# A change to a kernel

A Trainium2 kernel in Tile for eight cores. Each change is traced through the code before it is run; then its result is given, and at the end why.

## The inputs

From the reference program:

~~~python
D_MODEL = 2048
BATCH = 1
SEQ = 256
DEPTH = 1
CHUNK = 64
HEAD_DIM = 64
N_HEADS_SWA = 16
N_KV_SWA = 4
N_HEADS_FOX = 16
WINDOW = 128
WINDOW_CHUNKS = WINDOW // CHUNK
Q_BLOCK = 128
ROPE_THETA = 10000.0
D_FF = 5632
CONV_W = 3
EPS = 1e-5
NEG_INF = -1e30
MIX_WIDTH = (N_HEADS_SWA + N_HEADS_FOX) * HEAD_DIM
SWA_Q = N_HEADS_SWA * HEAD_DIM
SWA_KV = N_KV_SWA * HEAD_DIM
FOX_W = N_HEADS_FOX * HEAD_DIM
IN_SPLITS = (SWA_Q, SWA_KV, SWA_KV, FOX_W, FOX_W, FOX_W, N_HEADS_FOX)
IN_WIDTH = SWA_Q + 2 * SWA_KV + 3 * FOX_W + N_HEADS_FOX
kernel_name = "hymba_swa_sink_fox_convffn"
_drawn_inputs = setup_float32
def setup_float32(seed: int = 0) -> dict:
    key = jax.random.key(0)
    ks = jax.random.split(key, 14)
    f32 = jnp.float32
    x = jax.random.normal(ks[0], (BATCH, SEQ, D_MODEL), f32)
    norm_mix = 1.0 + 0.02 * jax.random.normal(ks[1], (DEPTH, D_MODEL), f32)
    w_in = jax.random.normal(ks[2], (DEPTH, D_MODEL, IN_WIDTH), f32) * D_MODEL ** -0.5
    sinks = 0.5 * jax.random.normal(ks[3], (DEPTH, N_HEADS_SWA), f32)
    b_f = jax.random.uniform(ks[4], (DEPTH, N_HEADS_FOX), f32, 1.0, 5.0)
    w_o = jax.random.normal(ks[5], (DEPTH, MIX_WIDTH, D_MODEL), f32) * MIX_WIDTH ** -0.5
    norm_ffn = 1.0 + 0.02 * jax.random.normal(ks[6], (DEPTH, D_MODEL), f32)
    w_up = jax.random.normal(ks[7], (DEPTH, D_MODEL, 2 * D_FF), f32) * D_MODEL ** -0.5
    conv_w = jax.random.normal(ks[8], (DEPTH, CONV_W, 2 * D_FF), f32) * CONV_W ** -0.5
    conv_b = 0.01 * jax.random.normal(ks[9], (DEPTH, 2 * D_FF), f32)
    w_down = jax.random.normal(ks[10], (DEPTH, D_FF, D_MODEL), f32) * D_FF ** -0.5
    norm_final = 1.0 + 0.02 * jax.random.normal(ks[11], (D_MODEL,), f32)
    return {"x": x, "norm_mix": norm_mix, "w_in": w_in, "sinks": sinks, "b_f": b_f,
            "w_o": w_o, "norm_ffn": norm_ffn, "w_up": w_up, "conv_w": conv_w,
            "conv_b": conv_b, "w_down": w_down, "norm_final": norm_final}
def setup_float32(seed=0):
    import zlib
    import numpy as np
    out = dict(_drawn_inputs(seed))
    spreads = {}
    factors = {'norm_mix': 5.78, 'sinks': 8.0, 'norm_ffn': 3.85, 'conv_b': 8.0, 'norm_final': 2.909}
    for name, (base, spread) in spreads.items():
        noise = np.random.default_rng([zlib.crc32(name.encode()), seed]).standard_normal(out[name].shape)
        drawn = base * np.exp(spread * noise) if base else spread * noise
        out[name] = __import__('jax').numpy.asarray(drawn.astype(out[name].dtype))
    for name, factor in factors.items():
        out[name] = (out[name] * factor).astype(out[name].dtype)
    return out
def setup_inputs():
    return {k: jnp.asarray(v).astype(jnp.bfloat16) for k, v in setup_float32(0).items()}
~~~

## The kernel

This version passes the check below.

~~~python
import numpy as np
import ml_dtypes
from concourse import mybir, bass
ALU = mybir.AluOpType
ACTF = mybir.ActivationFunctionType
BF = mybir.dt.bfloat16
HF = mybir.dt.float16
F32 = mybir.dt.float32
G8 = [list(range(8))]
def input_shard_spec():
    m = ("core_a", "core_b", "hbm")
    return {"w_o": (None, None, m), "w_down": (None, None, m)}
def _tables():
    bf = ml_dtypes.bfloat16
    t = np.arange(256)
    cb = np.zeros((128, 128 + 384), np.float32)
    cb[:, :128] = np.eye(128)
    k = np.arange(128)[:, None]
    cb[:, 128:384] = (k <= t[None]) / 256.0
    cb[:, 384:512] = (k <= np.arange(128)[None]) / 256.0
    mask = np.zeros((2, 128, 384), np.float32)
    for ty in range(2):
        for qb, (c0, n) in enumerate(((0, 128), (128, 256))):
            q = np.arange(128)[:, None] + 128 * qb
            kk = np.arange(n)[None]
            if ty == 0:
                d = q // 64 - kk // 64
                ok = (d >= 0) & (d <= 1)
            else:
                ok = kk <= q
            mask[ty, :, c0:c0 + n] = np.where(ok, 0.0, -1e31)
    inv = (1.0 / (np.float32(10000.0) ** (np.arange(32, dtype=np.float32) * np.float32(2.0 / 64)))).astype(np.float32)
    ang = t.astype(np.float32)[:, None] * inv[None]
    tf = np.zeros((2, 128, 196), np.float32)
    tf[:, 68:72, 195] = -1.0
    for tb in range(2):
        a = ang[tb * 128:tb * 128 + 128]
        tf[0, :, tb * 96:tb * 96 + 32] = np.cos(a)
        tf[0, :, tb * 96 + 32:tb * 96 + 64] = -np.sin(a)
        tf[0, :, tb * 96 + 64:tb * 96 + 96] = np.sin(a)
        tf[1, :, tb * 96:tb * 96 + 32] = 1.0
    tf[0, :, 192] = -1.0
    tf[1, :, 193] = 1e30
    tf[1, :, 194] = 1.0
    sel = np.zeros((8, 4, 256), np.float16)
    for part in range(2):
        for h in range(4):
            sel[4 * part + h, h, :] = 2048.0
    return cb.astype(bf), mask.astype(bf), tf, sel, np.eye(128, dtype=np.float16)
def kernel(tc, ins, outs):
    nc = tc.nc
    out = outs[0]
    cbn, maskn, tfn, seln, id16n = _tables()
    cb_d = nc.inline_tensor(cbn)
    mask_d = nc.inline_tensor(maskn)
    tf_d = nc.inline_tensor(tfn)
    sel_d = nc.inline_tensor(seln)
    id16_d = nc.inline_tensor(id16n)
    V, A, P, T, S = nc.vector, nc.scalar, nc.gpsimd, nc.tensor, nc.sync
    LNEXP = "natural_log_exp_and_others"
    SYNC = mybir.DependencyInfo(mybir.DependencyClass.Sync, mybir.DependencyReason.DATA)
    with (
        tc.sbuf_pool(name="sbuf", bufs=1) as pool,
        tc.tile_pool(name="ps", bufs=8, space=bass.MemoryType.PSUM) as psp,
    ):
        def bank(shape, dtype=F32):
            n = 1
            for s in shape[1:]:
                n *= s
            w = 2048 // (4 if dtype == F32 else 2)
            t = psp.tile([128, w], dtype, name="bk", tag="bk")
            ap = t[0:shape[0], 0:n]
            if len(shape) == 3:
                ap = ap.rearrange("p (a b) -> p a b", a=shape[1])
            return ap
        def sb(shape, dtype, name, tag=None, bufs=1):
            if tag is None:
                return pool.tile(shape, dtype, name=name)
            return pool.tile(shape, dtype, name=name, tag=tag, bufs=bufs)
        def load(dst, src, eng=S, after=None):
            d = eng.dma_start(out=dst, in_=src)
            if after is not None:
                tc.add_manual_dep(d.ins, after.ins.name, SYNC, reason="exchange first")
            return d
        names = [("mix", [128, 2, 8, 2, 128], HF), ("h2", [128, 2, 8, 2, 128], BF),
                 ("ss0", [8, 128], F32), ("ss1", [8, 128], F32)]
        names += [(f"g{b}", [128 if b < 5 else 64, 8, 256], BF) for b in range(6)]
        names += [("y0", [128, 8, 129], F32), ("y1", [128, 8, 65], F32), ("y2", [128, 8, 65], F32)]
        E = {n: sb(s, d, "x_" + n) for n, s, d in names}
        with (
            tc.manual_schedule(),
            tc.collective(replica_groups=G8, shared_outs=[E[n][:] for n, _, _ in names], sems=15) as cc,
        ):
            nsem = [0]
            def send(dst, src, repeat):
                sem = cc.sems[nsem[0]]
                nsem[0] += 1
                inc = cc.remote_dma_broadcast_einops(dst, src, remote_sem=sem, repeat=repeat)
                cc.wait_inc(sem, inc, acquire=[dst])
                return cc.last_trigger
            xs = [sb([128, 2048], BF, "xs0", "xs0"), sb([128, 2048], BF, "xs1", "xs1")]
            cb = sb([128, 512], BF, "cb")
            nmr = sb([16, 128], BF, "nmr")
            id16 = sb([128, 128], HF, "id16")
            qa = [sb([72, 4, 128], HF, f"qa{tb}") for tb in range(2)]
            ka = [sb([72, 4, 128], HF, f"ka{tb}") for tb in range(2)]
            xv = ins["x"][0].rearrange("(b p) d -> p b d", p=128)
            load(xs[0][:, 0:1024], xv[:, 0, 0:1024])
            load(cb[:, 0:128], cb_d[:, 0:128], A)
            load(nmr[:], ins["norm_mix"][0].rearrange("(k p) -> k p", p=128), A)
            load(xs[0][:, 1024:2048], xv[:, 0, 1024:2048])
            A.preload_act_table_set(LNEXP)
            load(xs[1][:], xv[:, 1, :])
            pid = nc.partition_id()
            ty = pid // 4
            p4 = pid % 4
            def hsel(h):
                return (p4 + ty * (h + 4 - p4)) % 4
            wi = ins["w_in"][0].rearrange("(k p) n -> p k n", p=128)
            wk = sb([128, 4160], BF, "wk", "w0")[:].rearrange("p (k f) -> p k f", f=260)
            wq = sb([128, 4160], BF, "wq", "w1")[:, 0:4096].rearrange("p (k f) -> p k f", f=256)
            wv = sb([128, 4160], BF, "wv", "w2")[:, 0:4096].rearrange("p (k f) -> p k f", f=256)
            koff = 1024 + ty * (256 * pid + 512)
            qoff = 256 * pid + 512 * ty
            voff = 1280 + ty * (256 * pid + 1280)
            tf = sb([128, 196], F32, "tf")
            mask = sb([128, 384], BF, "mask")
            bfb = sb([128, 4], BF, "bfb")
            snk = sb([128, 4], BF, "snk")
            load(wk[:, 0:8, 0:256], wi[:, 0:8, bass.ds(koff, 256)])
            load(wk[:, 8:16, 0:256], wi[:, 8:16, bass.ds(koff, 256)])
            load(wk[:, :, 256:260], wi[:, :, bass.ds(4608 + 4 * p4, 4)])
            load(bfb[:], ins["b_f"][0:1, bass.ds(4 * p4, 4)].to_broadcast([128, 4]))
            load(tf[:], tf_d[bass.ds(ty, 1), :, :].rearrange("a p f -> (a p) f"))
            load(wq[:, 0:8, :], wi[:, 0:8, bass.ds(qoff, 256)])
            load(id16[:], id16_d[:, :])
            load(cb[:, 128:512], cb_d[:, 128:512])
            load(wq[:, 8:16, :], wi[:, 8:16, bass.ds(qoff, 256)])
            load(wv[:, 0:8, :], wi[:, 0:8, bass.ds(voff, 256)])
            load(snk[:], ins["sinks"][0:1, bass.ds(4 * p4, 4)].to_broadcast([128, 4]))
            for tb in range(2):
                load(qa[tb][64:72, :, :], sel_d[:, :, 0:128])
            load(mask[:], mask_d[bass.ds(ty, 1), :, :].rearrange("a p f -> (a p) f"))
            load(wv[:, 8:16, :], wi[:, 8:16, bass.ds(voff, 256)])
            wo = sb([128, 16, 256], BF, "wo")
            xo = sb([128, 2, 256], BF, "xo")
            nfr = sb([2, 128], BF, "nfr")
            wu = [sb([128, 16, 768], BF, "wug"), sb([128, 16, 704], BF, "wuv")]
            wuv = ins["w_up"][0].rearrange("(k p) n -> p k n", p=128)
            def load_up(a, k0, k1, c0, c1, after=None):
                load(wu[a][:, k0:k1, c0:c1], wuv[:, k0:k1, bass.ds(704 * pid + 5632 * a + c0, c1 - c0)], after=after)
            cr = sb([11, 4, 128], BF, "cr")
            cw = ins["conv_w"][0]
            cbv = ins["conv_b"]
            def load_conv(a):
                o = 704 * pid + 5632 * a
                load(cr[5 * a:5 * a + 5, 0:3, :], cw[:, bass.ds(o, 640)].rearrange("j (b p) -> b j p", p=128), P)
                load(cr[10:11, 0:3, 64 * a:64 * a + 64], cw[:, bass.ds(o + 640, 64)].unsqueeze(0), P)
                load(cr[5 * a:5 * a + 5, 3, :], cbv[0, bass.ds(o, 640)].rearrange("(b p) -> b p", p=128), P)
                load(cr[10:11, 3, 64 * a:64 * a + 64], cbv[0:1, bass.ds(o + 640, 64)], P)
            load(wo[:, 0:8, :], ins["w_o"][0].rearrange("(k p) n -> p k n", p=128)[:, 0:8, :])
            load(xo[:], xv[:, :, bass.ds(256 * pid, 256)])
            load(nfr[:], ins["norm_ffn"][0, bass.ds(256 * pid, 256)].rearrange("(k p) -> k p", p=128))
            load(wo[:, 8:16, :], ins["w_o"][0].rearrange("(k p) n -> p k n", p=128)[:, 8:16, :])
            load_up(0, 0, 8, 0, 256)
            load_up(0, 8, 16, 0, 256)
            load_up(1, 0, 8, 0, 256)
            load_up(1, 8, 16, 0, 256)
            ident = cb[:, 0:128]
            eps = sb([128, 1], F32, "eps")
            V.memset(eps[:], 1e-5)
            ones1 = sb([128, 1], BF, "ones1")
            V.memset(ones1[:], 1.0)
            ones8 = sb([8, 128], F32, "ones8")
            V.memset(ones8[:], 1.0)
            ut = [sb([128, 258], F32, f"ut{i}") for i in range(3)]
            for u in ut:
                V.memset(u[:, 0:2], 0.0)
            trif = sb([128, 384], F32, "trif")
            wrm = sb([128, 512], BF, "wrm")
            V.memset(wrm[:], 0.0)
            def warm(n, w=512):
                d = bank([128, 512])
                for _ in range(n):
                    T.matmul(d[:, 0:w], lhsT=wrm[:, 0:128], rhs=wrm[:, 0:w], start=True, stop=True)
            gT = sb([128, 16], F32, "gT")
            xT = [sb([128, 16, 128], HF, f"xT{tb}") for tb in range(2)]
            corr = [sb([128, 1], F32, f"corr{tb}") for tb in range(2)]
            junkA = sb([128, 1024], BF, "junkA")
            junkV = sb([128, 1024], BF, "junkV")
            diag = [sb([128, 128], BF, f"diag{tb}") for tb in range(2)]
            ssq = [sb([128, 3], F32, f"ssq{tb}") for tb in range(2)]
            st = [sb([128, 6], F32, f"st{tb}") for tb in range(2)]
            def squares(tb):
                x = xs[tb]
                A.activation(out=junkA[:], in_=x[:, 0:1024], func=ACTF.Square, accum_out=ssq[tb][:, 0:1])
                V.scalar_tensor_tensor(out=junkV[:, 0:640], in0=x[:, 1024:1664], scalar=1.0, in1=x[:, 1024:1664], op0=ALU.mult, op1=ALU.mult, accum_out=ssq[tb][:, 1:2])
                A.activation(out=junkA[:, 0:384], in_=x[:, 1664:2048], func=ACTF.Square, accum_out=ssq[tb][:, 2:3])
            def rstd(tb):
                q = ssq[tb]
                V.scalar_tensor_tensor(out=st[tb][:, 0:1], in0=q[:, 0:1], scalar=q[:, 1:2], in1=q[:, 2:3], op0=ALU.add, op1=ALU.add)
                A.activation(out=st[tb][:, 1:2], in_=st[tb][:, 0:1], func=ACTF.Ln, scale=1.0 / 2048, bias=eps[:])
                A.activation(out=st[tb][:, 2:3], in_=st[tb][:, 1:2], func=ACTF.Exp, scale=-0.5)
            def mkdiag(tb):
                V.tensor_scalar(out=diag[tb][:], in0=ident, scalar1=st[tb][:, 2:3], scalar2=None, op0=ALU.mult)
                rb = sb([128, 1], BF, f"rb{tb}")
                P.tensor_copy(out=rb[:], in_=st[tb][:, 2:3])
                P.tensor_copy(out=st[tb][:, 3:4], in_=rb[:])
            def corrs(tb):
                V.reciprocal(out=st[tb][:, 4:5], in_=st[tb][:, 3:4])
                V.tensor_tensor(out=corr[tb][:], in0=st[tb][:, 4:5], in1=st[tb][:, 2:3], op=ALU.mult)
            def xmm(tb, kq):
                pt = bank([128, 4, 128])
                for i in range(4):
                    kb = 4 * kq + i
                    T.matmul(pt[:, i, :], lhsT=xs[tb][:, 128 * kb:128 * kb + 128], rhs=diag[tb][:], start=True, stop=True)
                return pt
            def xevac(tb, kq, pt, eng):
                if eng is V:
                    V.tensor_tensor(out=xT[tb][:, 4 * kq:4 * kq + 4, :], in0=pt, in1=gT[:, 4 * kq:4 * kq + 4].unsqueeze(2).to_broadcast([128, 4, 128]), op=ALU.mult)
                else:
                    for i in range(4):
                        kb = 4 * kq + i
                        A.activation(out=xT[tb][:, kb, :], in_=pt[:, i, :], func=ACTF.Copy, scale=gT[:, kb:kb + 1])
            def project(ps, w, n, tb, k0=0, k1=16):
                for kb in range(k0, k1):
                    T.matmul(ps, lhsT=xT[tb][:, kb, :], rhs=w[:, kb, 0:n], start=(kb == 0), stop=(kb == 15))
            def rope(ps, tb):
                p4d = ps[:, 0:256].rearrange("p (h t f) -> p h t f", h=4, t=2)
                c = corr[tb][:]
                t1 = sb([128, 256], F32, "t1", "t1", 2)
                t2 = sb([128, 256], F32, "t2", "t2", 2)
                t2v = t2[:].rearrange("p (h t f) -> p h t f", h=4, t=2)
                o = 96 * tb
                V.scalar_tensor_tensor(out=t1[:].rearrange("p (g f) -> p g f", f=32), in0=ps[:, 0:256].rearrange("p (g f) -> p g f", f=32), scalar=c,
                                       in1=tf[:, o:o + 32].unsqueeze(1).to_broadcast([128, 8, 32]), op0=ALU.mult, op1=ALU.mult)
                for t in range(2):
                    V.scalar_tensor_tensor(out=t2v[:, :, t, :], in0=p4d[:, :, 1 - t, :], scalar=c,
                                           in1=tf[:, o + 32 + 32 * t:o + 64 + 32 * t].unsqueeze(1).to_broadcast([128, 4, 32]), op0=ALU.mult, op1=ALU.mult)
                return t1, t2
            k16 = [sb([128, 256], HF, f"k16{tb}") for tb in range(2)]
            q16 = [sb([128, 256], HF, f"q16{tb}") for tb in range(2)]
            v16 = [sb([128, 256], HF, f"v16{tb}") for tb in range(2)]
            z = sb([128, 2, 4, 4], F32, "z")
            nl = sb([128, 2, 8], F32, "nl")
            def kpost(ps, tb):
                V.scalar_tensor_tensor(out=z[:, tb, 0, :], in0=ps[:, 256:260], scalar=corr[tb][:], in1=bfb[:], op0=ALU.mult, op1=ALU.add)
                t1, t2 = rope(ps, tb)
                for h in range(4):
                    P.tensor_tensor(out=k16[tb][:, 64 * h:64 * h + 64], in0=t1[:, bass.ds(64 * hsel(h), 64)], in1=t2[:, bass.ds(64 * hsel(h), 64)], op=ALU.add)
            def qpost(ps, tb):
                t1, t2 = rope(ps, tb)
                V.tensor_tensor(out=q16[tb][:], in0=t1[:], in1=t2[:], op=ALU.add)
            def vpost(ps, tb):
                vn = sb([128, 256], HF, f"vn{tb}")
                A.activation(out=vn[:], in_=ps, func=ACTF.Copy, scale=corr[tb][:])
                for h in range(4):
                    P.tensor_copy(out=v16[tb][:, 64 * h:64 * h + 64], in_=vn[:, bass.ds(64 * hsel(h), 64)])
            def headT(src, dst, eng):
                ps = bank([64, 512], HF)
                for h in range(4):
                    T.transpose(ps[:, 128 * h:128 * h + 128], src[:, 64 * h:64 * h + 64], id16[:])
                d = dst[0:64, :, :].rearrange("p h f -> p (h f)")
                if eng is A:
                    A.activation(out=d, in_=ps, func=ACTF.Copy)
                else:
                    V.tensor_copy(out=d, in_=ps)
            ns = sb([128, 4], F32, "ns")
            neg = [sb([128, 4, 129], F32, "neg0"), sb([128, 4, 257], F32, "neg1")]
            pe = [sb([128, 4, 129], HF, "pe0"), sb([128, 4, 257], HF, "pe1")]
            pn = [sb([128, 4, 128], HF, "pn0"), sb([128, 4, 256], HF, "pn1")]
            pT = [sb([128, 4, 128], HF, "pT0"), sb([128, 4, 256], HF, "pT1")]
            mx = [sb([128, 4], F32, f"mx{qb}") for qb in range(2)]
            den = [sb([128, 4], F32, f"den{qb}") for qb in range(2)]
            rc = [sb([128, 4], F32, f"rc{qb}") for qb in range(2)]
            mixs = [sb([128, 2, 128], HF, f"mixs{qb}") for qb in range(2)]
            def scores(qb):
                res = []
                for h in range(4):
                    if qb == 0 or h % 2 == 0:
                        if qb == 0:
                            s4 = bank([128, 4, 128]) if h == 0 else s4
                        else:
                            s4 = bank([128, 2, 256])
                    s = s4[:, h if qb == 0 else h % 2, :]
                    for t in range(qb + 1):
                        T.matmul(s[:, 128 * t:128 * t + 128], lhsT=qa[qb][:, h, :], rhs=ka[t][:, h, :], start=True, stop=True)
                    res.append(s)
                return res
            def smax(qb, h, s):
                n = 128 * (qb + 1)
                c0 = 128 * qb
                V.tensor_tensor_reduce(out=neg[qb][:, h, 0:n], in0=s, in1=mask[:, c0:c0 + n], scale=-0.125, scalar=ns[:, h:h + 1], op0=ALU.add, op1=ALU.min, accum_out=mx[qb][:, h:h + 1])
                A.activation(out=pe[qb][:, h, :], in_=neg[qb][:, h, :], func=ACTF.Exp, scale=-1.0, bias=mx[qb][:, h:h + 1], accum_out=den[qb][:, h:h + 1])
            def norm(qb, h):
                n = 128 * (qb + 1)
                V.reciprocal(out=rc[qb][:, h:h + 1], in_=den[qb][:, h:h + 1])
                V.tensor_scalar(out=pn[qb][:, h, :], in0=pe[qb][:, h, 0:n], scalar1=rc[qb][:, h:h + 1], scalar2=None, op0=ALU.mult)
            def ptrans(qb, h):
                n = 128 * (qb + 1)
                tp = bank([128, n], HF)
                for t in range(qb + 1):
                    T.transpose(tp[:, 128 * t:128 * t + 128], pn[qb][:, h, 128 * t:128 * t + 128], id16[:])
                A.activation(out=pT[qb][:, h, :], in_=tp, func=ACTF.Copy)
            def pv(qb, h, om):
                r0 = 64 * (h % 2)
                for t in range(qb + 1):
                    T.matmul(om[r0:r0 + 64, :], lhsT=v16[t][:, 64 * h:64 * h + 64], rhs=pT[qb][:, h, 128 * t:128 * t + 128], start=(t == 0), stop=(t == qb))
            nfT = sb([128, 2], F32, "nfT")
            x1b = sb([128, 2, 256], BF, "x1b")
            h2s = [sb([128, 2, 128], BF, f"h2s{tb}") for tb in range(2)]
            sq = sb([128, 2, 128], BF, "sq", "sq", 2)
            rbc = sb([128, 2, 128], F32, "rbc")
            def residual(tb):
                x1p = [bank([128, 128]), bank([128, 128])]
                for m in range(2):
                    T.matmul(x1p[m], lhsT=xo[:, tb, 128 * m:128 * m + 128], rhs=ident, start=True, stop=False)
                return x1p
            def oproj(tb, x1p):
                ssp = bank([1, 128])
                sq = sb([128, 2, 128], BF, f"sq{tb}")
                for m in range(2):
                    for r in range(8):
                        for pr in range(2):
                            T.matmul(x1p[m], lhsT=wo[:, 2 * r + pr, 128 * m:128 * m + 128], rhs=E["mix"][:, tb, r, pr, :], start=False, stop=(r == 7 and pr == 1))
                    A.activation(out=h2s[tb][:, m, :], in_=x1p[m], func=ACTF.Copy, scale=nfT[:, m:m + 1])
                    A.activation(out=sq[:, m, :], in_=x1p[m], func=ACTF.Square)
                    V.tensor_copy(out=x1b[:, m, 128 * tb:128 * tb + 128], in_=x1p[m])
                t = send(E["h2"][:, tb, :, :, :], h2s[tb][:], "R p a f -> S p R a f")
                for m in range(2):
                    T.matmul(ssp, lhsT=ones1[:], rhs=sq[:, m, :], start=(m == 0), stop=(m == 1))
                ss1 = sb([1, 128], F32, f"ss1{tb}")
                V.tensor_copy(out=ss1[:], in_=ssp)
                send(E[f"ss{tb}"][:], ss1[:], "R p f -> S (R p) f")
                return t
            def rstd_rows(tb):
                rp = bank([128, 128])
                T.matmul(rp, lhsT=ones8[:], rhs=E[f"ss{tb}"][:], start=True, stop=True)
                A.activation(out=rbc[:, tb, :], in_=rp, func=ACTF.Ln, scale=1.0 / 2048, bias=eps[:])
                A.activation(out=rbc[:, tb, :], in_=rbc[:, tb, :], func=ACTF.Exp, scale=-0.5)
            squares(0)
            warm(9)
            gp = bank([128, 16], BF)
            T.transpose(gp, nmr[:], ident[0:16, 0:16])
            rstd(0)
            mkdiag(0)
            V.tensor_copy(out=gT[:], in_=gp)
            squares(1)
            pts = [xmm(0, kq) for kq in range(4)]
            warm(3)
            xevac(0, 0, pts[0], V)
            rstd(1)
            xevac(0, 1, pts[1], A)
            xevac(0, 2, pts[2], V)
            mkdiag(1)
            xevac(0, 3, pts[3], V)
            corrs(0)
            P.tensor_copy(out=trif[:], in_=cb[:, 128:512])
            pts = [xmm(1, kq) for kq in range(4)]
            warm(1)
            def logsig(tb):
                zt = z[:, tb, :, :]
                A.activation(out=zt[:, 1, :], in_=zt[:, 0, :], func=ACTF.Abs)
                A.activation(out=zt[:, 1, :], in_=zt[:, 1, :], func=ACTF.Exp, scale=-1.0)
                A.activation(out=zt[:, 1, :], in_=zt[:, 1, :], func=ACTF.Ln, scale=1.0, bias=1.0)
                V.tensor_scalar(out=zt[:, 2, :], in0=zt[:, 0, :], scalar1=-1.0, scalar2=0.0, op0=ALU.mult, op1=ALU.max)
                V.tensor_tensor(out=zt[:, 3, :], in0=zt[:, 1, :], in1=zt[:, 2, :], op=ALU.add)
                V.tensor_scalar(out=nl[:, tb, :].rearrange("p (a b) -> p a b", a=2), in0=zt[:, 3, :].unsqueeze(1).to_broadcast([128, 2, 4]), scalar1=tf[:, 194:195], scalar2=None, op0=ALU.mult)
            fh = sb([72, 256], HF, "fh")
            def cumul(tb, last=None):
                fps = bank([128, 128])
                T.matmul(fps[64:72, :], lhsT=nl[:, 0, :], rhs=trif[:, 128 * tb:128 * tb + 128], start=True, stop=(tb == 0))
                if tb == 1:
                    T.matmul(fps[64:72, :], lhsT=nl[:, 1, :], rhs=trif[:, 256:384], start=False, stop=True)
                c = slice(128 * tb, 128 * tb + 128)
                V.tensor_copy(out=fh[64:72, c], in_=fps[64:72, :])
                V.scalar_tensor_tensor(out=ka[tb][64:72, :, :], in0=fh[64:72, c].unsqueeze(1).to_broadcast([8, 4, 128]), scalar=tf[64:72, 195:196], in1=fps[64:72, :].unsqueeze(1).to_broadcast([8, 4, 128]), op0=ALU.mult, op1=ALU.add)
            kps0 = bank([128, 260])
            project(kps0, wk, 260, 0)
            for kq in range(4):
                xevac(1, kq, pts[kq], A if kq == 1 else V)
            corrs(1)
            kpost(kps0, 0)
            logsig(0)
            kps1 = bank([128, 260])
            project(kps1, wk, 260, 1)
            kpost(kps1, 1)
            load_conv(0)
            load_conv(1)
            logsig(1)
            qps0 = bank([128, 256])
            project(qps0, wq, 256, 0, 0, 12)
            headT(k16[0], ka[0], A)
            cumul(0)
            project(qps0, wq, 256, 0, 12, 16)
            qpost(qps0, 0)
            qps1 = bank([128, 256])
            project(qps1, wq, 256, 1, 0, 8)
            headT(k16[1], ka[1], A)
            cumul(1)
            project(qps1, wq, 256, 1, 8, 14)
            headT(q16[0], qa[0], A)
            project(qps1, wq, 256, 1, 14, 16)
            V.tensor_scalar(out=ns[:], in0=snk[:], scalar1=tf[:, 192:193], scalar2=tf[:, 193:194], op0=ALU.mult, op1=ALU.add)
            for qb in range(2):
                n = 128 * (qb + 1)
                V.tensor_copy(out=neg[qb][:, :, n:n + 1], in_=ns[:].unsqueeze(2))
            vps0 = bank([128, 256])
            vps1 = bank([128, 256])
            def vproj(tb, k0, k1):
                project(vps1 if tb else vps0, wv, 256, tb, k0, k1)
            def vpost1():
                vn = sb([128, 256], HF, "vn1")
                V.tensor_scalar(out=vn[:], in0=vps1, scalar1=corr[1][:], scalar2=None, op0=ALU.mult)
                for h in range(4):
                    P.tensor_copy(out=v16[1][:, 64 * h:64 * h + 64], in_=vn[:, bass.ds(64 * hsel(h), 64)])
            def mixout(qb, pr, om):
                V.tensor_copy(out=mixs[qb][:, pr, :], in_=om)
            sc0 = scores(0)
            vproj(0, 0, 9)
            qpost(qps1, 1)
            smax(0, 0, sc0[0])
            smax(0, 1, sc0[1])
            headT(q16[1], qa[1], A)
            vproj(0, 9, 16)
            norm(0, 0)
            smax(0, 2, sc0[2])
            norm(0, 1)
            smax(0, 3, sc0[3])
            ptrans(0, 0)
            vpost(vps0, 0)
            vproj(1, 0, 3)
            sc1 = scores(1)
            ptrans(0, 1)
            norm(0, 2)
            smax(1, 0, sc1[0])
            vproj(1, 3, 6)
            ptrans(0, 2)
            norm(0, 3)
            smax(1, 1, sc1[1])
            vproj(1, 6, 9)
            ptrans(0, 3)
            oms0 = [bank([128, 128]), bank([128, 128])]
            pv(0, 0, oms0[0])
            pv(0, 1, oms0[0])
            smax(1, 2, sc1[2])
            vproj(1, 9, 13)
            pv(0, 2, oms0[1])
            pv(0, 3, oms0[1])
            mixout(0, 0, oms0[0])
            smax(1, 3, sc1[3])
            mixout(0, 1, oms0[1])
            t_e10 = send(E["mix"][:, 0, :, :, :], mixs[0][:], "R p a f -> S p R a f")
            vproj(1, 13, 16)
            norm(1, 0)
            ptrans(1, 0)
            norm(1, 1)
            ptrans(1, 1)
            vpost1()
            norm(1, 2)
            ptrans(1, 2)
            norm(1, 3)
            oms1 = [bank([128, 128]), bank([128, 128])]
            warm(1)
            pv(1, 0, oms1[0])
            ptrans(1, 3)
            warm(1, 256)
            pv(1, 1, oms1[0])
            mixout(1, 0, oms1[0])
            pv(1, 2, oms1[1])
            warm(1)
            pv(1, 3, oms1[1])
            mixout(1, 1, oms1[1])
            t_e11 = send(E["mix"][:, 1, :, :, :], mixs[1][:], "R p a f -> S p R a f")
            nfp = bank([128, 2], BF)
            T.transpose(nfp, nfr[:], ident[0:2, 0:2])
            V.tensor_copy(out=nfT[:], in_=nfp)
            xp = residual(0)
            t_e20 = oproj(0, xp)
            xp = residual(1)
            t_e21 = oproj(1, xp)
            load_up(0, 0, 4, 256, 704, t_e10)
            load_up(0, 4, 8, 256, 704, t_e11)
            load_up(0, 8, 12, 256, 704, t_e20)
            load_up(0, 12, 16, 256, 704, t_e21)
            for (a, k0, k1) in ((1, 0, 8), (1, 8, 16)):
                load_up(a, k0, k1, 256, 704, t_e21)
            nfin = sb([128, 256], BF, "nfin")
            load(nfin[:], ins["norm_final"][bass.ds(256 * pid, 256)].unsqueeze(0).to_broadcast([128, 256]))
            wdt = [sb([128, 4160], BF, f"wd{i}", f"w{i}")[:, 0:4096].rearrange("p (b k f) -> p b k f", b=2, f=256) for i in range(3)]
            wd = [wdt[b // 2][0:128 if b < 5 else 64, b % 2, :, :] for b in range(6)]
            wdv = ins["w_down"][0].rearrange("(r f) n -> f r n", r=8)
            def load_wd(b, after=None):
                load(wd[b], wdv[128 * b:128 * b + (128 if b < 5 else 64), :, :], after=after)
            load_wd(0)
            cp = bank([128, 4, 12], BF)
            for j in range(4):
                T.transpose(cp[:, j, 0:11], cr[:, j, :], ident[0:11, 0:11])
            cT = sb([128, 4, 12], F32, "cT")
            V.tensor_copy(out=cT[:, :, 0:11], in_=cp[:, :, 0:11])
            H = E["h2"]
            def up(ps, a, b, t0, t1):
                for r in range(8):
                    for m in range(2):
                        kb = 2 * r + m
                        lt = wu[a][:, kb, 128 * b:128 * b + 128] if a < 2 else wu[0][:, kb, 640:768]
                        T.matmul(ps[:, t0:t1, :], lhsT=lt, rhs=H[:, t0:t1, r, m, :], start=(kb == 0), stop=(kb == 15))
            cv = {}
            nblk = [0]
            def conv_a(ps, a, b):
                u = ut[nblk[0] % 3]
                nblk[0] += 1
                ci = 5 * a + b if a < 2 else 10
                V.tensor_tensor(out=u[:, 2:258], in0=ps.rearrange("p a b -> p (a b)"), in1=rbc[:].rearrange("p a b -> p (a b)"), op=ALU.mult)
                c0 = sb([128, 256], F32, "c0", "c0", 6)
                A.activation(out=c0[:], in_=u[:, 2:258], func=ACTF.Identity, scale=cT[:, 2, ci:ci + 1], bias=cT[:, 3, ci:ci + 1])
                return u, c0, a, b, ci
            def conv_b(st):
                u, c0, a, b, ci = st
                V.scalar_tensor_tensor(out=c0[:], in0=u[:, 1:257], scalar=cT[:, 1, ci:ci + 1], in1=c0[:], op0=ALU.mult, op1=ALU.add)
                V.scalar_tensor_tensor(out=c0[:], in0=u[:, 0:256], scalar=cT[:, 0, ci:ci + 1], in1=c0[:], op0=ALU.mult, op1=ALU.add)
                if a == 0:
                    A.activation(out=c0[:], in_=c0[:], func=ACTF.Silu)
                    cv[b] = c0
                    return
                n = 128
                if a == 1:
                    g = cv[b]
                else:
                    n = 64
                    g = sb([128, 256], F32, "c0", "c0", 6)
                    A.activation(out=g[0:64, :], in_=c0[0:64, :], func=ACTF.Silu)
                    v0 = sb([64, 256], F32, "v0")
                    V.tensor_copy(out=v0[:], in_=c0[64:128, :])
                    c0 = v0
                gs = sb([n, 256], BF, f"gs{b}")
                V.tensor_tensor(out=gs[:], in0=g[0:n, :], in1=c0[0:n, :], op=ALU.mult)
                t = send(E[f"g{b}"][:], gs[:], "R p f -> S p R f")
                for w in {0: (1,), 1: (2, 3), 2: (5, 4)}.get(b, ()):
                    load_wd(w, t)
            pend = [None]
            def conv(ps, a, b):
                st = conv_a(ps, a, b)
                if pend[0] is not None:
                    conv_b(pend[0])
                pend[0] = st
            early = [(0, 0), (1, 0), (0, 1), (1, 1)]
            eps_ = []
            for i, (a, b) in enumerate(early):
                ps = bank([128, 2, 128])
                up(ps, a, b, 0, 1)
                eps_.append(ps)
                if i == 1:
                    rstd_rows(0)
            for i, (a, b) in enumerate(early):
                up(eps_[i], a, b, 1, 2)
                if i == 0:
                    rstd_rows(1)
                conv(eps_[i], a, b)
            for ks in range(0, 16, 8):
                P.tensor_copy(out=wu[0][:, ks:ks + 8, 704:768], in_=wu[1][:, ks:ks + 8, 640:704])
            for a, b in [(0, 2), (0, 3), (1, 2), (1, 3), (2, 5), (0, 4), (1, 4)]:
                ps = bank([128, 2, 128])
                up(ps, a, b, 0, 2)
                conv(ps, a, b)
            conv_b(pend[0])
            A.preload_act_table_set(LNEXP)
            def resid2(x2, tb):
                for m in range(2):
                    T.matmul(x2[:, 128 * m:128 * m + 128], lhsT=x1b[:, m, 128 * tb:128 * tb + 128], rhs=ident, start=(m == 0), stop=False, skip_group_check=True)
            def down(x2, tb, bs, c0, c1, last=False, o=0):
                for b in bs:
                    for r in range(8):
                        T.matmul(x2[:, c0 - o:c1 - o], lhsT=E[f"g{b}"][:, r, 128 * tb:128 * tb + 128], rhs=wd[b][:, r, c0:c1], start=False, stop=(last and b == bs[-1] and r == 7), skip_group_check=True)
            def combine(x2, i, c0, c1, o=0):
                n = (c1 - c0) // 2
                y = sb([128, n + 1], F32, f"y{i}")
                A.activation(out=junkA[:, c0:c1], in_=x2[:, c0 - o:c1 - o], func=ACTF.Square, accum_out=y[:, n:n + 1])
                V.tensor_tensor(out=y[:, 0:n].bitcast(BF), in0=x2[:, c0 - o:c1 - o], in1=nfin[:, c0:c1], op=ALU.mult)
                send(E[f"y{i}"][:], y[:], "R p f -> S p R f")
            def sums(i, n, dst):
                V.tensor_reduce(out=dst, in_=E[f"y{i}"][:, :, n:n + 1].rearrange("p a b -> p (a b)"), axis=mybir.AxisListType.X, op=ALU.add)
            fs = sb([128, 8], F32, "fs")
            def finish(tb):
                if tb == 0:
                    sums(0, 128, fs[:, 0:1])
                    A.activation(out=fs[:, 1:2], in_=fs[:, 0:1], func=ACTF.Ln, scale=1.0 / 2048, bias=eps[:])
                    parts = [(E["y0"], 128, 0)]
                else:
                    sums(2, 64, fs[:, 5:6])
                    A.activation(out=fs[:, 1:2], in_=fs[:, 5:6], func=ACTF.Ln, scale=1.0 / 2048, bias=fs[:, 4:5])
                    parts = [(E["y1"], 64, 0), (E["y2"], 64, 128)]
                A.activation(out=fs[:, 2:3], in_=fs[:, 1:2], func=ACTF.Exp, scale=-0.5)
                yo = sb([128, 2048], BF, f"yo{tb}", f"xs{tb}")[:].rearrange("p (a b) -> p a b", a=8)
                for i, q in enumerate((S, A)):
                    for ya, n, c in parts:
                        V.tensor_scalar(out=yo[:, 4 * i:4 * i + 4, c:c + 2 * n], in0=ya[:, 4 * i:4 * i + 4, 0:n].bitcast(BF), scalar1=fs[:, 2:3], scalar2=None, op0=ALU.mult)
                    load(out[0, 128 * tb:128 * tb + 128, 1024 * i:1024 * i + 1024], yo[:, 4 * i:4 * i + 4, :].rearrange("p a b -> p (a b)"), q)
            xa = bank([128, 256])
            xb = [bank([128, 128]), bank([128, 128])]
            resid2(xa, 0)
            for m in range(2):
                T.matmul(xb[m], lhsT=x1b[:, m, 128:256], rhs=ident, start=True, stop=False, skip_group_check=True)
            down(xa, 0, [0, 1, 2, 3, 5, 4], 0, 256, True)
            combine(xa, 0, 0, 256)
            down(xb[0], 1, [0, 1, 2, 3, 5, 4], 0, 128, True, 0)
            finish(0)
            combine(xb[0], 1, 0, 128, 0)
            down(xb[1], 1, [0, 1, 2, 3, 5, 4], 128, 256, True, 128)
            sums(1, 64, fs[:, 3:4])
            V.tensor_scalar(out=fs[:, 4:5], in0=fs[:, 3:4], scalar1=1.0 / 2048, scalar2=1e-5, op0=ALU.mult, op1=ALU.add)
            combine(xb[1], 2, 128, 256, 128)
            finish(1)
~~~

## The check

Each version is built for the chip and then run in the instruction-level simulator with its race detector on. The run must end, and the outputs must be finite and agree with the reference within bounds. A version can fail by a data race, a semaphore race, a deadlock, NaN or inf, wrong values, a read of memory that it has not written, or a refusal by the build. The simulator fills memory that was never written with NaN and refuses most reads of bytes that still belong to an earlier tile. Tile gives a tile its slot at its first write; tiles of one tag take their slots in the order in which the code first writes them, while other ready work may be reordered; a deadlock over slots is found when the kernel is built.

## Change 1, to the kernel above

~~~diff
--- before.py
+++ after.py
@@ -36,8 +36,8 @@
     for tb in range(2):
         a = ang[tb * 128:tb * 128 + 128]
         tf[0, :, tb * 96:tb * 96 + 32] = np.cos(a)
-        tf[0, :, tb * 96 + 32:tb * 96 + 64] = -np.sin(a)
-        tf[0, :, tb * 96 + 64:tb * 96 + 96] = np.sin(a)
+        tf[0, :, tb * 96 + 32:tb * 96 + 64] = np.sin(a)
+        tf[0, :, tb * 96 + 64:tb * 96 + 96] = -np.sin(a)
         tf[1, :, tb * 96:tb * 96 + 32] = 1.0
     tf[0, :, 192] = -1.0
     tf[1, :, 193] = 1e30
@@ -164,8 +164,6 @@
             load(wo[:, 8:16, :], ins["w_o"][0].rearrange("(k p) n -> p k n", p=128)[:, 8:16, :])
             load_up(0, 0, 8, 0, 256)
             load_up(0, 8, 16, 0, 256)
-            load_up(1, 0, 8, 0, 256)
-            load_up(1, 8, 16, 0, 256)
             ident = cb[:, 0:128]
             eps = sb([128, 1], F32, "eps")
             V.memset(eps[:], 1e-5)
@@ -225,46 +223,34 @@
             def project(ps, w, n, tb, k0=0, k1=16):
                 for kb in range(k0, k1):
                     T.matmul(ps, lhsT=xT[tb][:, kb, :], rhs=w[:, kb, 0:n], start=(kb == 0), stop=(kb == 15))
-            def rope(ps, tb):
-                p4d = ps[:, 0:256].rearrange("p (h t f) -> p h t f", h=4, t=2)
+            def rope(ps, tb, nm):
                 c = corr[tb][:]
-                t1 = sb([128, 256], F32, "t1", "t1", 2)
-                t2 = sb([128, 256], F32, "t2", "t2", 2)
-                t2v = t2[:].rearrange("p (h t f) -> p h t f", h=4, t=2)
+                t1 = sb([128, 256], HF, f"t1{nm}{tb}")
+                t2 = sb([128, 256], HF, f"t2{nm}{tb}")
                 o = 96 * tb
                 V.scalar_tensor_tensor(out=t1[:].rearrange("p (g f) -> p g f", f=32), in0=ps[:, 0:256].rearrange("p (g f) -> p g f", f=32), scalar=c,
                                        in1=tf[:, o:o + 32].unsqueeze(1).to_broadcast([128, 8, 32]), op0=ALU.mult, op1=ALU.mult)
-                for t in range(2):
-                    V.scalar_tensor_tensor(out=t2v[:, :, t, :], in0=p4d[:, :, 1 - t, :], scalar=c,
-                                           in1=tf[:, o + 32 + 32 * t:o + 64 + 32 * t].unsqueeze(1).to_broadcast([128, 4, 32]), op0=ALU.mult, op1=ALU.mult)
+                V.scalar_tensor_tensor(out=t2[:].rearrange("p (h f) -> p h f", h=4), in0=ps[:, 0:256].rearrange("p (h f) -> p h f", h=4), scalar=c,
+                                       in1=tf[:, o + 32:o + 96].unsqueeze(1).to_broadcast([128, 4, 64]), op0=ALU.mult, op1=ALU.mult)
                 return t1, t2
-            k16 = [sb([128, 256], HF, f"k16{tb}") for tb in range(2)]
-            q16 = [sb([128, 256], HF, f"q16{tb}") for tb in range(2)]
-            v16 = [sb([128, 256], HF, f"v16{tb}") for tb in range(2)]
             z = sb([128, 2, 4, 4], F32, "z")
             nl = sb([128, 2, 8], F32, "nl")
             def kpost(ps, tb):
                 V.scalar_tensor_tensor(out=z[:, tb, 0, :], in0=ps[:, 256:260], scalar=corr[tb][:], in1=bfb[:], op0=ALU.mult, op1=ALU.add)
-                t1, t2 = rope(ps, tb)
+                return rope(ps, tb, "k")
+            vn = [sb([128, 256], HF, f"vn{tb}") for tb in range(2)]
+            def hcol(h):
+                return bass.ds(64 * hsel(h), 64)
+            def headT(tt, dst, own):
+                ps = bank([64, 512])
                 for h in range(4):
-                    P.tensor_tensor(out=k16[tb][:, 64 * h:64 * h + 64], in0=t1[:, bass.ds(64 * hsel(h), 64)], in1=t2[:, bass.ds(64 * hsel(h), 64)], op=ALU.add)
-            def qpost(ps, tb):
-                t1, t2 = rope(ps, tb)
-                V.tensor_tensor(out=q16[tb][:], in0=t1[:], in1=t2[:], op=ALU.add)
-            def vpost(ps, tb):
-                vn = sb([128, 256], HF, f"vn{tb}")
-                A.activation(out=vn[:], in_=ps, func=ACTF.Copy, scale=corr[tb][:])
-                for h in range(4):
-                    P.tensor_copy(out=v16[tb][:, 64 * h:64 * h + 64], in_=vn[:, bass.ds(64 * hsel(h), 64)])
-            def headT(src, dst, eng):
-                ps = bank([64, 512], HF)
-                for h in range(4):
-                    T.transpose(ps[:, 128 * h:128 * h + 128], src[:, 64 * h:64 * h + 64], id16[:])
-                d = dst[0:64, :, :].rearrange("p h f -> p (h f)")
-                if eng is A:
-                    A.activation(out=d, in_=ps, func=ACTF.Copy)
-                else:
-                    V.tensor_copy(out=d, in_=ps)
+                    for i in range(2):
+                        c = hcol(h) if own else slice(64 * h, 64 * h + 64)
+                        w = tt[i][:, c]
+                        if i == 1:
+                            w = w.rearrange("p (t f) -> p t f", t=2)[:, ::-1, :]
+                        T.matmul(ps[:, 128 * h:128 * h + 128], lhsT=w, rhs=id16[:], start=(i == 0), stop=(i == 1))
+                A.activation(out=dst[0:64, :, :].rearrange("p h f -> p (h f)"), in_=ps, func=ACTF.Copy)
             ns = sb([128, 4], F32, "ns")
             neg = [sb([128, 4, 129], F32, "neg0"), sb([128, 4, 257], F32, "neg1")]
             pe = [sb([128, 4, 129], HF, "pe0"), sb([128, 4, 257], HF, "pe1")]
@@ -305,7 +291,7 @@
             def pv(qb, h, om):
                 r0 = 64 * (h % 2)
                 for t in range(qb + 1):
-                    T.matmul(om[r0:r0 + 64, :], lhsT=v16[t][:, 64 * h:64 * h + 64], rhs=pT[qb][:, h, 128 * t:128 * t + 128], start=(t == 0), stop=(t == qb))
+                    T.matmul(om[r0:r0 + 64, :], lhsT=vn[t][:, hcol(h)], rhs=pT[qb][:, h, 128 * t:128 * t + 128], start=(t == 0), stop=(t == qb))
             nfT = sb([128, 2], F32, "nfT")
             x1b = sb([128, 2, 256], BF, "x1b")
             h2s = [sb([128, 2, 128], BF, f"h2s{tb}") for tb in range(2)]
@@ -317,7 +303,6 @@
                     T.matmul(x1p[m], lhsT=xo[:, tb, 128 * m:128 * m + 128], rhs=ident, start=True, stop=False)
                 return x1p
             def oproj(tb, x1p):
-                ssp = bank([1, 128])
                 sq = sb([128, 2, 128], BF, f"sq{tb}")
                 for m in range(2):
                     for r in range(8):
@@ -327,12 +312,14 @@
                     A.activation(out=sq[:, m, :], in_=x1p[m], func=ACTF.Square)
                     V.tensor_copy(out=x1b[:, m, 128 * tb:128 * tb + 128], in_=x1p[m])
                 t = send(E["h2"][:, tb, :, :, :], h2s[tb][:], "R p a f -> S p R a f")
+                return t, sq
+            def sumsq(tb, sq):
+                ssp = bank([1, 128])
                 for m in range(2):
                     T.matmul(ssp, lhsT=ones1[:], rhs=sq[:, m, :], start=(m == 0), stop=(m == 1))
                 ss1 = sb([1, 128], F32, f"ss1{tb}")
                 V.tensor_copy(out=ss1[:], in_=ssp)
                 send(E[f"ss{tb}"][:], ss1[:], "R p f -> S (R p) f")
-                return t
             def rstd_rows(tb):
                 rp = bank([128, 128])
                 T.matmul(rp, lhsT=ones8[:], rhs=E[f"ss{tb}"][:], start=True, stop=True)
@@ -367,120 +354,122 @@
                 V.tensor_tensor(out=zt[:, 3, :], in0=zt[:, 1, :], in1=zt[:, 2, :], op=ALU.add)
                 V.tensor_scalar(out=nl[:, tb, :].rearrange("p (a b) -> p a b", a=2), in0=zt[:, 3, :].unsqueeze(1).to_broadcast([128, 2, 4]), scalar1=tf[:, 194:195], scalar2=None, op0=ALU.mult)
             fh = sb([72, 256], HF, "fh")
+            fl = sb([72, 256], HF, "fl")
             def cumul(tb, last=None):
                 fps = bank([128, 128])
                 T.matmul(fps[64:72, :], lhsT=nl[:, 0, :], rhs=trif[:, 128 * tb:128 * tb + 128], start=True, stop=(tb == 0))
                 if tb == 1:
                     T.matmul(fps[64:72, :], lhsT=nl[:, 1, :], rhs=trif[:, 256:384], start=False, stop=True)
                 c = slice(128 * tb, 128 * tb + 128)
-                V.tensor_copy(out=fh[64:72, c], in_=fps[64:72, :])
-                V.scalar_tensor_tensor(out=ka[tb][64:72, :, :], in0=fh[64:72, c].unsqueeze(1).to_broadcast([8, 4, 128]), scalar=tf[64:72, 195:196], in1=fps[64:72, :].unsqueeze(1).to_broadcast([8, 4, 128]), op0=ALU.mult, op1=ALU.add)
+                A.activation(out=fh[64:72, c], in_=fps[64:72, :], func=ACTF.Copy)
+                V.scalar_tensor_tensor(out=fl[64:72, c], in0=fh[64:72, c], scalar=tf[64:72, 195:196], in1=fps[64:72, :], op0=ALU.mult, op1=ALU.add)
+                P.tensor_copy(out=ka[tb][64:72, :, :], in_=fl[64:72, c].unsqueeze(1).to_broadcast([8, 4, 128]))
             kps0 = bank([128, 260])
             project(kps0, wk, 260, 0)
             for kq in range(4):
                 xevac(1, kq, pts[kq], A if kq == 1 else V)
             corrs(1)
-            kpost(kps0, 0)
+            k0 = kpost(kps0, 0)
             logsig(0)
             kps1 = bank([128, 260])
-            project(kps1, wk, 260, 1)
-            kpost(kps1, 1)
-            load_conv(0)
-            load_conv(1)
+            project(kps1, wk, 260, 1, 0, 11)
+            headT(k0, ka[0], True)
+            project(kps1, wk, 260, 1, 11, 16)
+            k1 = kpost(kps1, 1)
+            qps0 = bank([128, 256])
+            project(qps0, wq, 256, 0, 0, 2)
+            cumul(0)
             logsig(1)
-            qps0 = bank([128, 256])
-            project(qps0, wq, 256, 0, 0, 12)
-            headT(k16[0], ka[0], A)
-            cumul(0)
-            project(qps0, wq, 256, 0, 12, 16)
-            qpost(qps0, 0)
-            qps1 = bank([128, 256])
-            project(qps1, wq, 256, 1, 0, 8)
-            headT(k16[1], ka[1], A)
-            cumul(1)
-            project(qps1, wq, 256, 1, 8, 14)
-            headT(q16[0], qa[0], A)
-            project(qps1, wq, 256, 1, 14, 16)
+            project(qps0, wq, 256, 0, 2, 11)
+            headT(k1, ka[1], True)
+            project(qps0, wq, 256, 0, 11, 16)
+            q0 = rope(qps0, 0, "q")
             V.tensor_scalar(out=ns[:], in0=snk[:], scalar1=tf[:, 192:193], scalar2=tf[:, 193:194], op0=ALU.mult, op1=ALU.add)
             for qb in range(2):
                 n = 128 * (qb + 1)
-                V.tensor_copy(out=neg[qb][:, :, n:n + 1], in_=ns[:].unsqueeze(2))
+                P.tensor_copy(out=neg[qb][:, :, n:n + 1], in_=ns[:].unsqueeze(2))
+            qps1 = bank([128, 256])
+            project(qps1, wq, 256, 1, 0, 2)
+            cumul(1)
+            load_conv(0)
+            load_conv(1)
+            project(qps1, wq, 256, 1, 2, 8)
+            headT(q0, qa[0], False)
+            project(qps1, wq, 256, 1, 8, 13)
             vps0 = bank([128, 256])
             vps1 = bank([128, 256])
             def vproj(tb, k0, k1):
                 project(vps1 if tb else vps0, wv, 256, tb, k0, k1)
-            def vpost1():
-                vn = sb([128, 256], HF, "vn1")
-                V.tensor_scalar(out=vn[:], in0=vps1, scalar1=corr[1][:], scalar2=None, op0=ALU.mult)
-                for h in range(4):
-                    P.tensor_copy(out=v16[1][:, 64 * h:64 * h + 64], in_=vn[:, bass.ds(64 * hsel(h), 64)])
             def mixout(qb, pr, om):
-                V.tensor_copy(out=mixs[qb][:, pr, :], in_=om)
+                return V.tensor_copy(out=mixs[qb][:, pr, :], in_=om)
             sc0 = scores(0)
-            vproj(0, 0, 9)
-            qpost(qps1, 1)
+            project(qps1, wq, 256, 1, 13, 16)
             smax(0, 0, sc0[0])
             smax(0, 1, sc0[1])
-            headT(q16[1], qa[1], A)
-            vproj(0, 9, 16)
+            q1 = rope(qps1, 1, "q")
+            vproj(0, 0, 7)
+            headT(q1, qa[1], False)
+            smax(0, 2, sc0[2])
             norm(0, 0)
-            smax(0, 2, sc0[2])
+            smax(0, 3, sc0[3])
             norm(0, 1)
-            smax(0, 3, sc0[3])
+            vproj(0, 7, 11)
             ptrans(0, 0)
-            vpost(vps0, 0)
-            vproj(1, 0, 3)
             sc1 = scores(1)
+            smax(1, 0, sc1[0])
+            norm(0, 2)
             ptrans(0, 1)
-            norm(0, 2)
-            smax(1, 0, sc1[0])
-            vproj(1, 3, 6)
-            ptrans(0, 2)
+            vproj(0, 11, 14)
             norm(0, 3)
             smax(1, 1, sc1[1])
-            vproj(1, 6, 9)
+            ptrans(0, 2)
+            vproj(0, 14, 16)
+            A.activation(out=vn[0][:], in_=vps0, func=ACTF.Copy, scale=corr[0][:])
             ptrans(0, 3)
+            vproj(1, 0, 5)
             oms0 = [bank([128, 128]), bank([128, 128])]
             pv(0, 0, oms0[0])
             pv(0, 1, oms0[0])
+            mixout(0, 0, oms0[0])
             smax(1, 2, sc1[2])
-            vproj(1, 9, 13)
             pv(0, 2, oms0[1])
             pv(0, 3, oms0[1])
-            mixout(0, 0, oms0[0])
+            m0 = mixout(0, 1, oms0[1])
+            t_e10 = send(E["mix"][:, 0, :, :, :], mixs[0][:], "R p a f -> S p R a f")
+            norm(1, 0)
             smax(1, 3, sc1[3])
-            mixout(0, 1, oms0[1])
-            t_e10 = send(E["mix"][:, 0, :, :, :], mixs[0][:], "R p a f -> S p R a f")
-            vproj(1, 13, 16)
-            norm(1, 0)
+            vproj(1, 5, 8)
             ptrans(1, 0)
             norm(1, 1)
+            vproj(1, 8, 12)
             ptrans(1, 1)
-            vpost1()
             norm(1, 2)
+            vproj(1, 12, 16)
             ptrans(1, 2)
+            V.tensor_scalar(out=vn[1][:], in0=vps1, scalar1=corr[1][:], scalar2=None, op0=ALU.mult)
             norm(1, 3)
             oms1 = [bank([128, 128]), bank([128, 128])]
-            warm(1)
             pv(1, 0, oms1[0])
             ptrans(1, 3)
-            warm(1, 256)
             pv(1, 1, oms1[0])
             mixout(1, 0, oms1[0])
             pv(1, 2, oms1[1])
             warm(1)
             pv(1, 3, oms1[1])
-            mixout(1, 1, oms1[1])
+            m1 = mixout(1, 1, oms1[1])
             t_e11 = send(E["mix"][:, 1, :, :, :], mixs[1][:], "R p a f -> S p R a f")
+            load_up(1, 0, 8, 0, 256, m0)
+            load_up(1, 8, 16, 0, 256, m1)
             nfp = bank([128, 2], BF)
             T.transpose(nfp, nfr[:], ident[0:2, 0:2])
             V.tensor_copy(out=nfT[:], in_=nfp)
-            xp = residual(0)
-            t_e20 = oproj(0, xp)
-            xp = residual(1)
-            t_e21 = oproj(1, xp)
-            load_up(0, 0, 4, 256, 704, t_e10)
-            load_up(0, 4, 8, 256, 704, t_e11)
+            xp0 = residual(0)
+            xp1 = residual(1)
+            t_e20, sq0 = oproj(0, xp0)
+            t_e21, sq1 = oproj(1, xp1)
+            sumsq(0, sq0)
+            load_up(0, 0, 4, 256, 704, t_e11)
+            load_up(0, 4, 8, 256, 704, t_e20)
             load_up(0, 8, 12, 256, 704, t_e20)
             load_up(0, 12, 16, 256, 704, t_e21)
             for (a, k0, k1) in ((1, 0, 8), (1, 8, 16)):
@@ -550,7 +539,9 @@
                 ps = bank([128, 2, 128])
                 up(ps, a, b, 0, 1)
                 eps_.append(ps)
-                if i == 1:
+                if i == 0:
+                    sumsq(1, sq1)
+                if i == 2:
                     rstd_rows(0)
             for i, (a, b) in enumerate(early):
                 up(eps_[i], a, b, 1, 2)
@@ -607,7 +598,7 @@
             finish(0)
             combine(xb[0], 1, 0, 128, 0)
             down(xb[1], 1, [0, 1, 2, 3, 5, 4], 128, 256, True, 128)
+            combine(xb[1], 2, 128, 256, 128)
             sums(1, 64, fs[:, 3:4])
             V.tensor_scalar(out=fs[:, 4:5], in0=fs[:, 3:4], scalar1=1.0 / 2048, scalar2=1e-5, op0=ALU.mult, op1=ALU.add)
-            combine(xb[1], 2, 128, 256, 128)
             finish(1)
~~~

### Trace

1. The hunks, in order.
- `_tables`: the sine columns of `tf[0]` swap sign.
- `load_up(1, ..., 0, 256)` (two loads into `wu[1]`) leave the early part and return after the attention, gated on `m0` and `m1`.
- `rope`: fp16 `t1`/`t2`, one name per (k/q, tb); one operation for `t2`, without the half swap. `k16`, `q16`, `v16`, `qpost`, `vpost` go.
- `headT`: two accumulating matmuls per head into an fp32 bank; `hcol(h)` is a register-held offset on TensorE; a reversed view is used for `t2`.
- `pv` reads `vn[t][:, hcol(h)]`.
- `oproj` splits into `oproj` and `sumsq`, which moves the `ss` send.
- `cumul`: new tile `fl`, `fh` on ScalarE, `ka` rows written by GpSimd.
- Projection and attention order changes; bank tag "bk" is used in a new order; the `neg` sink column moves to GpSimd.
- Tail: `combine(xb[1], 2, ...)` goes before `sums(1, ...)`.

2. Rope values. Before, half t=0 of the second term was x2·(-sin) and half t=1 was x1·sin. Now columns `o+32:o+64` hold sin and `o+64:o+96` hold -sin, with no swap, so `t2` holds [x1·sin, x2·(-sin)]. `w.rearrange("p (t f) -> p t f", t=2)[:, ::-1, :]` presents [x2·(-sin), x1·sin]. With identity as the moving operand, row m of the output is column m of `w`, so rows 0–31 get x1·cos - x2·sin and rows 32–63 get x2·cos + x1·sin. These match. For `ty` = 1 the sine columns are 0 and the cosine columns 1: `t2` is zero and finite.

3. Head choice. K used `hsel(h)` on both terms; `headT(k0, ka[0], True)` does too. Q was copied in plain order; `False` gives `slice(64 * h, 64 * h + 64)`. V used `hsel(h)` in its copy; `pv` now applies it in the read. `hsel` is at most 3, so an offset of 192 plus 64 columns ends at 256. No read leaves the tile.

4. Does `headT` accumulate correctly? `bank([64, 512])` is fp32, 2048 bytes, exactly one bank. For h = 0: i=0 starts on columns 0–127, i=1 adds. For h = 1 the start clears the bits of the whole bank in these quadrants, but head 0 is finished and only its data matter; the Trainium skill's PSUM page says the bits are cleared, not the data. h = 3 writes 384–511. No group is left open across another's start.

5. Is the reversed stationary operand legal? It has steps -32 and 1 over 2 × 32 elements, fp16, 2-byte aligned, partitions from dim 0 only. The TensorE page names negative column steps in its range for fast weight load (which needs 128 columns, so this 64-column load does not use it). It does not state a ban on negative steps. How the builder forms `::-1` over a register offset is not printed. This remains a small unknown, not a finding. The GpSimd operands already used the same `bass.ds` form.

6. Are fp16 intermediates harmful? Previously the fp32 sum was rounded to fp16 by `k16`/`q16`. Now each product is rounded and their sum is rounded again at `dst`. That is about 2^-11 relative per term, finer than the bf16 inputs. The path for `ty` = 1 rounds once as before.

7. `cumul`. ScalarE writes `fh[64:72, c]`; VectorE writes `fl` = fh·tf + fps, where `tf[:, 195]` is 0 on 64–67 and -1 on 68–71. Thus high parts then remainders, as before, in fp16. GpSimd copies SBUF to SBUF with a source broadcast; no PSUM operand. The VectorE operation has SBUF inputs starting at 64 and a PSUM input, so no two SBUF inputs differ in quadrant. ScalarE and VectorE both read the `fps` bank, but VectorE needs `fh` first, so the reads are ordered.

8. Projection ranges. `kps1`: 0–11, 11–16. `qps0`: 0–2, 2–11, 11–16. `qps1`: 0–2, 2–8, 8–13, 13–16. `vps0`: 0–7, 7–11, 11–14, 14–16. `vps1`: 0–5, 5–8, 8–12, 12–16. Each covers kb 0 to 15 once, with start at 0 and stop at 15, and is read after its last piece.

9. Production before use. `ka[0]` gets rows 0–63 from `headT(k0)` and 64–71 from `cumul(0)`; `qa[0]` from `headT(q0)`; then `scores(0)`. `ka[1]` is complete after `cumul(1)`, `qa[1]` after `headT(q1, ...)`, then `scores(1)`. `cumul(0)` now precedes `logsig(1)` but reads only `nl[:, 0, :]`. `vn[0]` is written before `pv(0, 0)`, `vn[1]` before `pv(1, 0)`. `neg`'s last column is written by GpSimd, then read by `smax`. Every `norm` follows its `smax`, every `ptrans` its `norm`. Closed.

10. Could the eight banks deadlock? First writes in order, strictest reading (tile i takes the slot of i-8). Number: `kps0` 13, `kps1` 14, headT 15, `qps0` 16, fps 17, headT 18, `qps1` 19, fps 20, headT 21, sc0 22, `vps0` 23, headT 24, ptrans 25, sc1 26 and 27, ptrans 28, 29, 30, `vps1` 31, oms0 32 and 33, ptrans 34, 35, 36, oms1[0] 37, ptrans 38, oms1[1] 39.
- 27 takes 19: `q1 = rope(qps1, 1, "q")` is earlier.
- 30 takes 22: `smax(0, 3, ...)` is earlier.
- 31 takes 23: `vps0` was evacuated just before.
- 34 and 35 take 26 and 27: `smax(1, 3, sc1[3])` precedes `ptrans(1, 0)`.
- 39 takes 31: `vn[1]` was computed before.

Late part: warm 40, nfp 41, residuals 42–45, ssp 46, cp 47, early ps 48, ssp 49, ps 50 and 51, rp 52, ps 53, rp 54. Of these 48, 50, 51, 53 stay open; 55 takes 47, already copied, and 56 takes 48 after `conv`. No cycle.

11. Exchanges. The sends number mix 2, h2 2, ss 2, g 6, y 3 = 15, equal to `sems=15`, each with its own semaphore in an order identical on all cores. The order is now h2, h2, ss0, ss1. Before its `h2` send a core needs only `mix`. `up` at i=0 needs all `h2` of tb 0, sent before it; `sumsq(1, sq1)` follows; `rstd_rows(1)` follows that. No core waits for something a peer sends only after this core's own later step.

12. New dependencies. `mixout` now returns the copy, so `after.ins.name` names an instruction issued earlier; the `wu[1]` loads wait on VectorE work that needs none of them. Columns 0–255 of `wu[1]` are written before `up(ps, 1, 0, 0, 1)`. Names: `k0` and `k1` are rebound by a later loop only after `headT` used them; the parameters of `project` and `vproj` are local.

13. Space. Four fp32 rope buffers of 1024 bytes become eight fp16 of 512: equal. Six tiles of 512 go, `fl` adds 512. The total shrinks.

14. Tail. `combine(xb[1], 2, ...)` touches `junkA[:, 128:256]`, `y2` and its own send; `sums(1, ...)` reads `E["y1"]` and writes `fs[:, 3:4]`, still before `finish(1)`. No semaphore order changes.

15. Weighing. No fault was found in values, order, banks or semaphores. The riskiest new access is the reversed, register-offset stationary operand in `headT`; its values are settled by the swapped sine lines, its range by `hsel` at most 3. A build refusal of that view is the remaining doubt. The forecast is a pass.

Verdict before the run: it passes the check (chance of passing: 86 in 100).

### Result

The version was refused by the build.

~~~text
AssertionError: matmul: the stationary operand (lhsT) lowers to [[256, 128], [-32, 2], [1, 32]], which must be a [K, M] pattern with exactly one free dimension (got 3 dims including the partition dim); slice or rearrange lhsT so its free dims merge (the compiler back end: "RHS AP can only have one free dimension")
~~~

## Why change 1 failed

Another version passed the same check. Against the failing version (the hunks that bear on the fault; 4 others are left out):

~~~diff
--- before.py
+++ after.py
@@ -36,8 +36,8 @@
     for tb in range(2):
         a = ang[tb * 128:tb * 128 + 128]
         tf[0, :, tb * 96:tb * 96 + 32] = np.cos(a)
-        tf[0, :, tb * 96 + 32:tb * 96 + 64] = np.sin(a)
-        tf[0, :, tb * 96 + 64:tb * 96 + 96] = -np.sin(a)
+        tf[0, :, tb * 96 + 32:tb * 96 + 64] = -np.sin(a)
+        tf[0, :, tb * 96 + 64:tb * 96 + 96] = np.sin(a)
         tf[1, :, tb * 96:tb * 96 + 32] = 1.0
     tf[0, :, 192] = -1.0
     tf[1, :, 193] = 1e30
@@ -230,8 +230,11 @@
                 o = 96 * tb
                 V.scalar_tensor_tensor(out=t1[:].rearrange("p (g f) -> p g f", f=32), in0=ps[:, 0:256].rearrange("p (g f) -> p g f", f=32), scalar=c,
                                        in1=tf[:, o:o + 32].unsqueeze(1).to_broadcast([128, 8, 32]), op0=ALU.mult, op1=ALU.mult)
-                V.scalar_tensor_tensor(out=t2[:].rearrange("p (h f) -> p h f", h=4), in0=ps[:, 0:256].rearrange("p (h f) -> p h f", h=4), scalar=c,
-                                       in1=tf[:, o + 32:o + 96].unsqueeze(1).to_broadcast([128, 4, 64]), op0=ALU.mult, op1=ALU.mult)
+                p4d = ps[:, 0:256].rearrange("p (h t f) -> p h t f", h=4, t=2)
+                t2v = t2[:].rearrange("p (h t f) -> p h t f", h=4, t=2)
+                for t in range(2):
+                    V.scalar_tensor_tensor(out=t2v[:, :, t, :], in0=p4d[:, :, 1 - t, :], scalar=c,
+                                           in1=tf[:, o + 32 + 32 * t:o + 64 + 32 * t].unsqueeze(1).to_broadcast([128, 4, 32]), op0=ALU.mult, op1=ALU.mult)
                 return t1, t2
             z = sb([128, 2, 4, 4], F32, "z")
             nl = sb([128, 2, 8], F32, "nl")
@@ -247,8 +254,6 @@
                     for i in range(2):
                         c = hcol(h) if own else slice(64 * h, 64 * h + 64)
                         w = tt[i][:, c]
-                        if i == 1:
-                            w = w.rearrange("p (t f) -> p t f", t=2)[:, ::-1, :]
                         T.matmul(ps[:, 128 * h:128 * h + 128], lhsT=w, rhs=id16[:], start=(i == 0), stop=(i == 1))
                 A.activation(out=dst[0:64, :, :].rearrange("p h f -> p (h f)"), in_=ps, func=ACTF.Copy)
             ns = sb([128, 4], F32, "ns")
~~~

The message names a matmul whose `lhsT` lowers to `[[256, 128], [-32, 2], [1, 32]]`. In `headT`, that is the `i == 1` operand: `w = w.rearrange("p (t f) -> p t f", t=2)[:, ::-1, :]`. The slice `tt[i][:, c]` is 128 partitions of row length 256, then 64 columns of step 1. Splitting it gives `[32, 2], [1, 32]`; `::-1` turns the outer step to -32. Two free dims merge only if the outer step equals inner step times inner count, 1 × 32 = 32. Here it is -32, so two free dims remain, three with the partition dim. The rule, exactly one free dimension for the stationary operand, comes from the message. The `i == 0` operand keeps one free dim, and the first call traced is `headT(k0, ka[0], True)`.

The repair deletes the two reversing lines and does the half swap in `rope`: `t2v[:, :, t, :]` is written from `p4d[:, :, 1 - t, :]`, with the signs back to `-sin` first. `t2` then already holds [x2·(-sin), x1·sin], so `w` is a plain 64-column slice. This is a cure with the same values, not a silenced check. The original kernel had the swap in `rope` too, and `headT` transposed the plain slice of `k16` or `q16`.

On a chip. The build refuses this version, so no program exists and nothing reaches a chip.

The trace in hindsight. Step 5 went wrong. It reached the right operand, asked whether it is legal, and wrote it down correctly: "It has steps -32 and 1 over 2 × 32 elements". Beyond alignment and partitions it then tested only the sign of the step, against the TensorE page's fast-weight-load range. That range speaks of one step between columns. The step assumed that a stationary operand may have a second free dim, although no line of the passing kernel gives `lhsT` one: `wo[:, 2 * r + pr, 128 * m:128 * m + 128]`, `wrm[:, 0:128]` and `nl[:, 0, :]` all reduce to one. Only a moving operand keeps more: `rhs=H[:, t0:t1, r, m, :]` when `t0:t1` is 0:2; the output views, such as `ps[:, t0:t1, :]`, merge into one. Trying to merge -32 × 2 with 1 × 32 would have shown that it cannot be done. Step 15 carried the doubt as a small one and still forecast a pass.

The value check in step 2 is sound for the intended view, and the bank count in step 10 holds on a recount. No second fault was named.

To carry over. When a change feeds a rearranged or reversed view to `lhsT`, write its [step, count] pairs and check that the free dims merge into one (outer step = inner step × inner count); if they do not, the builder refuses it, and the reordering can go in the instruction that writes the operand.
